# A change to a kernel

A Trainium2 kernel in Tile. Each change is traced through the code before it is run; then its result is given, and at the end why.

## The inputs

From the reference program:

~~~python
D_MODEL = 1024
BATCH = 1
SEQ = 256
DEPTH = 2
CTX_LEN = 256
GRID_W = 64
MLA_HEADS = 8
QK_NOPE_DIM = 64
QK_ROPE_DIM = 32
QK_HEAD_DIM = QK_NOPE_DIM + QK_ROPE_DIM
V_HEAD_DIM = 64
Q_LORA_RANK = 256
KV_LORA_RANK = 128
MLA_OUT = MLA_HEADS * V_HEAD_DIM
CONV_DIM = 512
CONV_K = 3
IN_SPLITS = [Q_LORA_RANK,
             Q_LORA_RANK + KV_LORA_RANK,
             Q_LORA_RANK + KV_LORA_RANK + QK_ROPE_DIM,
             Q_LORA_RANK + KV_LORA_RANK + QK_ROPE_DIM + CONV_DIM,
             Q_LORA_RANK + KV_LORA_RANK + QK_ROPE_DIM + 2 * CONV_DIM]
D_IN = Q_LORA_RANK + KV_LORA_RANK + QK_ROPE_DIM + 3 * CONV_DIM
KV_COL_START = Q_LORA_RANK
KV_COL_END = Q_LORA_RANK + KV_LORA_RANK + QK_ROPE_DIM
MIX_WIDTH = MLA_OUT + CONV_DIM
D_FF = 2816
N_MOD = 9
ROPE_BASE = 10000.0
EPS = 1e-6
Q_BLOCK = 128
ATTN_SCALE = 1.0 / math.sqrt(QK_HEAD_DIM)
DEPTH_2 = 1
D_MIX = D_MODEL
ML_HEADS = 4
ML_HEAD_DIM = 128
ML_WIDTH = ML_HEADS * ML_HEAD_DIM
HG_HEADS = 4
CONV_W = 3
def setup_inputs(seed=0):
    out = dict(first_inputs(seed))
    for name, value in second_inputs(seed + 1).items():
        if name != "x":
            out[name + "_2"] = value
    return out
def setup_inputs(seed=0):
    import zlib
    import numpy as np
    out = dict(_drawn_inputs(seed))
    spreads = {}
    factors = {'ctx': 3.245,
     'b_ada': 3.037,
     'q_norm_w': 8.0,
     'kv_norm_w': 8.0,
     'norm1_w_2': 2.976,
     'mlstm_norm_w_2': 14.704,
     'hgrn_lb_logits_2': 8.0,
     'hgrn_norm_w_2': 3.113,
     'norm2_w_2': 6.541}
    for name, (base, spread) in spreads.items():
        noise = np.random.default_rng([zlib.crc32(name.encode()), seed]).standard_normal(out[name].shape)
        drawn = base * np.exp(spread * noise) if base else spread * noise
        out[name] = __import__('jax').numpy.asarray(drawn.astype(out[name].dtype))
    for name, factor in factors.items():
        out[name] = (out[name] * factor).astype(out[name].dtype)
    return out
~~~

## The kernel

This version passes the check below. Parts that the changes do not touch are left out, as marked.

~~~python
import math
from collections import deque
from contextlib import ExitStack
import numpy as np
import concourse.bass as bass
import concourse.tile as tile
from concourse import mybir
F32 = mybir.dt.float32
F32R = mybir.dt.float32r
I32 = mybir.dt.int32
U8 = mybir.dt.uint8
AF = mybir.ActivationFunctionType
# ... lines 13 to 15 left out
P = 128
T = 256
D = 1024
KD = 8
FF = 2816
NF = 22
# ... lines 22 to 25 left out
CHUNKS = [(0, 6), (6, 12), (12, 18), (18, 22)]
CTX = slice(0, T)
LAT = slice(T, 2 * T)
ALL = slice(0, 2 * T)
BOTH = [(CTX, 0), (LAT, 1)]
# ... lines 31 to 36 stand in the diff
    def __init__(self):
        self.cols, self.at, self.n = [], {}, 0
    def add(self, name, a):
        a = np.ascontiguousarray(a, np.float32)
        assert a.shape[0] == P
        self.at[name] = (self.n, a.shape[1])
        self.cols.append(a)
        self.n += a.shape[1]
    def array(self):
        return np.concatenate(self.cols, axis=1)
def _ktiles(w):
    K, M = w.shape
# ... lines 49 to 57 stand in the diff
    ar = (t // 64).astype(np.float32)[None, :] * inv[:, None]
    ac = (t % 64).astype(np.float32)[None, :] * inv[:, None]
    cos = np.concatenate([np.cos(ar), np.cos(ar), np.cos(ac), np.cos(ac)], axis=0)
    sin = np.concatenate([-np.sin(ar), np.sin(ar), -np.sin(ac), np.sin(ac)], axis=0)
    return cos.astype(np.float32), sin.astype(np.float32)
_SWAP = np.concatenate([np.arange(8, 16), np.arange(0, 8), np.arange(24, 32), np.arange(16, 24)])
def _layout(a):
    a = {k: np.asarray(v) for k, v in a.items()}
    out = {}
    out["xT"] = np.ascontiguousarray(
        np.concatenate([a["ctx"][0], a["x"][0]], axis=0).T.reshape(KD, P, 2 * T))
    out["c2T"] = np.ascontiguousarray(a["ctx_2"][0].T.reshape(KD, P, T))
    pk = _Pack()
    out["cc"] = np.concatenate([np.stack([_fm(a["c_ctx"]), _fm(a["c"][0])], axis=2).reshape(P, 16),
                                np.stack([_fm(a["c_ctx_2"]), _fm(a["c_2"][0])], axis=2).reshape(P, 16)], axis=1)
    pk.add("ident", np.eye(P, dtype=np.float32))
    pk.add("norm_w", _fm(a["norm_w"]))
    pk.add("b_ada", _fm(a["b_ada"]))
# ... lines 76 to 81 left out
    rope = np.zeros((P, T), np.float32)
# ... lines 83 to 85 left out
    pk.add("b_mod", _fm(a["b_mod_2"]))
    pk.add("norm1_w", _fm(a["norm1_w_2"]))
    pk.add("norm2_w", _fm(a["norm2_w_2"]))
    pk.add("final2_w", _fm(a["final_norm_w_2"]))
    gb = a["mlstm_gate_b_2"][0].reshape(4, 4)
    pk.add("gate_b", np.concatenate([np.tile(gb[i], 8) for i in (0, 2, 1, 3)])[:, None])
    pk.add("mconv", _fm(a["mlstm_conv_w_2"]))
    pk.add("mnorm", _fm(a["mlstm_norm_w_2"]))
    pk.add("hnorm", _fm(a["hgrn_norm_w_2"]))
    pk.add("fconv", _fm(a["ffn_conv_w_2"]))
    s, t = np.arange(P)[:, None], np.arange(P)[None, :]
    pk.add("tri", np.concatenate([np.where(s > t, BIG, 0.0), np.where(s < t, BIG, 0.0)], axis=1))
    out["pk"] = pk.array()
# ... lines 99 to 105 stand in the diff
            out[f"wfo{n}{i}"] = _ktiles(a[f"w_ffn{n}_out"][i])
        w = a["w_in"][i]
        kpe = w[:, 384:416]
        w = np.concatenate([w[:, 256:384], kpe, kpe, kpe, kpe[:, _SWAP], w[:, :256], w[:, 416:]], axis=1)
        out[f"win{i}"] = _ktiles(w)
        u = a["w_uq"][i].reshape(256, 8, 96)
        u = np.concatenate([u, u[:, :, 64:][:, :, _SWAP]], axis=2).reshape(256, 1024)
        out[f"wuq{i}"] = np.ascontiguousarray(u.reshape(2, P, 2, 4, P).transpose(2, 1, 3, 0, 4))
        kv = a["w_ukv"][i].reshape(128, 8, 128)
        out[f"wukv{i}"] = np.ascontiguousarray(
            np.concatenate([kv[:, :, :64].reshape(128, 512), kv[:, :, 64:].reshape(128, 512)], axis=1))
# ... lines 117 to 123 stand in the diff
    h = w[:, 2064:]
    out["w2"] = _ktiles(np.concatenate(
        [g, h[:, :512], h[:, 512:1536], w[:, 512:1024], w[:, :512], w[:, 1536:2048], h[:, 2048:]], axis=1))
    out["w2v"] = np.stack([_moving(h[:, 1536:2048]), _moving(w[:, 1024:1536])])
    out["wo2"] = _ktiles(a["w_out_2"][0])
    w = a["w_up_2"][0]
    out["wup"] = np.stack([_ktiles(w[:, :FF]), _ktiles(w[:, FF:])], axis=1)
    out["wdn"] = _ktiles(a["w_down_2"][0])
    return out, pk.at
class Trunk:
    def __init__(self, ctx, tc, aps, at):
        self.tc, self.nc, self.a, self.at = tc, tc.nc, aps, at
        pool = lambda name, bufs, **k: ctx.enter_context(tc.tile_pool(name=name, bufs=bufs, **k))
        self.cp = pool("cp", 1)
        self.xp = pool("xp", 8)
        self.ap = pool("ap", 21)
        self.wr = pool("wr", 5)
        self.ws = pool("ws", 4)
        self.tmp = pool("tmp", 8)
# ... lines 143 to 149 stand in the diff
        self.ones = self.cp.tile([P, T], F32, name="ones")
# ... lines 151 to 157 stand in the diff
        nc.sync.dma_start(out=self.pk[:, :n], in_=self.a["pk"][:, :n])
        self.ident = self.col("ident", 0, P)
        return lambda: nc.sync.dma_start(out=self.pk[:, n:], in_=self.a["pk"][:, n:])
    def col(self, name, i=0, n=1):
        o, _ = self.at[name]
        return self.pk[:, o + i:o + i + n]
    def ps(self, tag="B"):
        return self.pp.tile([P, 512], F32, tag=tag, name="ps", bufs={"A": 4, "B": 2, "O": 1}[tag])
    def next_ps(self):
        self.turn += 1
        return "OAB"[self.turn % 3]
    def slot(self, shape, dt=F32, name="a", tag="a"):
        return self.ap.tile([P] + list(shape), dt, tag=tag, name=name, **({"bufs": 4} if tag == "e" else {}))
    def pair(self, tag="a"):
        return self.slot([2, 512], F32R, "pr", tag)
    def tb(self, n=512, name="tb"):
        return self.tmp.tile([P, n], F32, tag="t", name=name)
    def ub(self, name="ub"):
        return self.tmp.tile([P, 512], F32, tag="u", name=name, bufs=2)
    def sm(self, n, name="sm"):
        return self.small.tile([P, n], F32, tag="s", name=name)
    def acc(self):
        return self.accp.tile([P, 512], F32, tag="acc", name="acc")
    def raw(self, src, shape, tag="wr"):
        t = (self.wr if tag == "wr" else self.ap).tile([P] + list(shape), F32, tag=tag, name="wr")
        self.nc.sync.dma_start(out=t, in_=src)
        return t
    def weight(self, src, a, b, pool=False):
        return self.split_w(self.raw(src, [a, b]), a, b, pool)
    def split_w(self, raw, a, b, pool=False, tag="ws"):
        nc = self.nc
        w = (self.ws if tag == "ws" else self.ap).tile([P, 2, a, b], F32R, tag=tag, name="ws")
        nc.scalar.copy(w[:, 0], raw)
        (nc.gpsimd if pool else nc.vector).tensor_tensor(out=w[:, 1], in0=raw, in1=w[:, 0], op=ALU.subtract)
# ... lines 192 to 197 left out
        mm(ps, sh, mh, start=start, stop=False)
        mm(ps, sh, ml, start=False, stop=False)
        mm(ps, sl, mh, start=False, stop=stop)
    def proj(self, h, w, sl, tag="B", hsl=None):
        ps = self.ps(tag)
# ... lines 203 to 207 left out
    def proj_n(self, h, ws, sls, tags):
        pss = [self.ps(t) for t in tags]
        n = len(h)
        for sl in sls:
            for k0, k1 in ((0, n - 5), (n - 5, n)):
                order = [(k, i) for k in range(k0, k1) for i in range(len(ws))]
                for k, i in order if k0 == 0 else sorted(order, key=lambda o: o[1]):
# ... lines 215 to 217 left out
        return pss
    def silu_c(self, name):
        nc = self.nc
        c32 = self.cp.tile([P, 2 * KD + 30], F32, name="c32_" + name)
        nc.vector.memset(c32, 0.0)
# ... lines 223 to 233 stand in the diff
            ps = box["ps"]
            for k, wt in zip((k0, k0 + 1), wts):
                for j in range(4):
                    nc.tensor.matmul(ps[32 * j:32 * j + 32], c32[:, 2 * k:2 * k + 32], wt[:, j, :],
                                     start=k == 0, stop=k == KD - 1)
            if k0 < KD - 2:
                return
# ... lines 241 to 249 stand in the diff
        while self.done < n and self.queue:
            self.done += 1
            load, piece = self.queue.popleft()
            piece(self.loaded.popleft() if self.loaded else load("wr"))
# ... lines 254 to 290 stand in the diff
            nc.scalar.activation(acc[:, sl], src[:, sl], AF.Square, scale=w)
        else:
            sq = self.tb(512, "sq")
            nc.scalar.activation(sq[:, sl], src[:, sl], AF.Square, scale=w)
            (nc.gpsimd if pool else nc.vector).tensor_tensor(out=acc[:, sl], in0=acc[:, sl], in1=sq[:, sl],
                                                             op=ALU.add)
    def rsqrt_small(self, ms, n):
# ... lines 298 to 303 left out
        for _ in range(3):
# ... lines 305 to 308 left out
    def rsmall(self, acc, n, sl):
        nc = self.nc
        c0, c1 = sl.start // P, sl.stop // P
        nt = c1 - c0
        ps = self.ps("A")
        for c in range(c0, c1):
            nc.tensor.matmul(ps[:, c - c0:c - c0 + 1], acc[:, c * P:c * P + P], self.ones[:, 0:1],
# ... lines 316 to 319 left out
    def spread(self, r, nt, sl):
        nc = self.nc
        dg = self.tb(512, "dg")
        nc.vector.tensor_tensor(out=dg[:, :nt * P].rearrange("p (c t) -> p c t", t=P),
                                in0=self.ident.unsqueeze(1).to_broadcast([P, nt, P]),
                                in1=r.unsqueeze(2).to_broadcast([P, nt, P]), op=ALU.mult)
        pr = self.ps("A")
        nc.tensor.matmul(pr[:, sl], self.ones[:, 0:P], dg[:, :nt * P], start=True, stop=True)
        return pr
    def rstat(self, acc, n, sl):
        return self.spread(self.rsmall(acc, n, sl), (sl.stop - sl.start) // P, sl)
    def modulate(self, h, x, r, A, sh, k, sl, s):
# ... lines 332 to 335 left out
        nc.scalar.activation(h[k][:, 0, sl], t[:, sl], AF.Identity, bias=sh[:, k, s:s + 1])
        nc.vector.scalar_tensor_tensor(out=h[k][:, 1, sl], in0=t[:, sl], scalar=sh[:, k, s:s + 1],
                                       in1=h[k][:, 0, sl], op0=ALU.add, op1=ALU.subtract)
    def norms(self, x, A, sh, streams, each=None, bg=0, pre=None):
        acc = self.acc()
        if len(streams) > 1:
            self.ahead(bg)
        h, todo = [], []
        for i, (sl, s) in enumerate(streams):
            for m in range(KD):
                if each:
                    each(m, sl, s)
                self.sumsq(acc, x[m], sl, m == 0, pool=len(streams) > 1)
                if pre and i == len(streams) - 1 and m == 3:
                    self.pre = [self.weight(src, KD, P) for src in pre]
                    self.ahead(bg)
                if todo:
                    h.append(self.pair())
                    todo.pop(0)()
            r = self.rstat(acc, D, sl)
            todo = [lambda k=k, r=r, sl=sl, s=s: self.modulate(h, x, r, A, sh, k, sl, s) for k in range(KD)]
            if i == len(streams) - 1:
                self.bg(bg)
        for f in todo:
            if len(h) < KD:
                h.append(self.pair())
            f()
        return h
    def residual(self, ps, x, gate, m, streams):
        for sl, s in streams:
            self.nc.vector.scalar_tensor_tensor(out=x[m][:, sl], in0=ps[:, sl], scalar=gate[:, m, s:s + 1],
                                                in1=x[m][:, sl], op0=ALU.mult, op1=ALU.add)
    def down_group(self, src, k0, nk, m0, nm, pool=False):
        return self.split_w(self.raw_group(src, k0, nk, m0, nm), nm * nk, P, pool)
    def raw_group(self, src, k0, nk, m0, nm):
        raw = self.wr.tile([P, nm * nk, P], F32, tag="wr", name="wr")
        self.nc.sync.dma_start(out=raw.rearrange("p (m k) c -> p m k c", k=nk),
                               in_=src[m0:m0 + nm, :, k0:k0 + nk, :].rearrange("m p k c -> p m k c"))
        return raw
    def down(self, x, acts, w, j, m, sl, gate, streams, tag=None, hsl=None):
        ps = self.proj(acts, w[:, :, j:j + len(acts), :], sl, tag or self.next_ps(), hsl)
        self.residual(ps, x, gate, m, streams)
    def tail(self, x, acts, src, k0, gate, hsl=None, pool=False):
        nk = len(acts)
        nm = KD // nk
        ws = []
        for g in range(nk):
            if 2 * g < nk:
                w = self.down_group(src, k0, nk, nm * g, nm, pool)
                ws += [w[:, :, nk * i:nk * i + nk] for i in range(nm)]
            else:
                raw = self.raw_group(src, k0, nk, nm * g, nm)
                for i in range(0, nm, 4 // nk):
                    w = self.split_w(raw[:, nk * i:nk * i + 4], 4, P, pool, "a")
# ... lines 390 to 396 stand in the diff
                n = ups(f)
                up(f, acts[f - c0:f - c0 + n])
# ... lines 399 to 415 stand in the diff
            n = len(out)
            ws = self.pre if f == 0 else [self.weight(wi[f, u], KD, P) for u in range(2)]
            if f == 0 and self.begun:
                pss, self.begun = self.begun, None
                for ps, w in zip(pss, ws):
                    for k in range(4, KD):
                        self.mm3(ps, w[:, 0, k, :], w[:, 1, k, :], h[k][:, 0], h[k][:, 1], False, k == KD - 1)
            else:
                pss = self.proj_n(h, ws, [s[0] for s in streams] if f == 0 else [sl],
                                  ["A", "A", "B", "B"] if n == 2 else ["AAB"[f % 3]] * 2)
            for i, a in enumerate(out):
                sg = self.tb(512, "sg")
                nc.scalar.activation(sg[:, sl], pss[2 * i][:, sl], AF.Silu)
                nc.vector.tensor_tensor(out=sg[:, sl], in0=sg[:, sl], in1=pss[2 * i + 1][:, sl], op=ALU.mult)
                self.split(sg[:, sl], a, sl)
        return self.ffn(x, sl, lambda f: 2 if f == 0 else 1, up, wo, gate, streams, bg)
    def small_norm(self, src, n, nw, sl):
        nc = self.nc
        acc = self.acc()
        for i, s in enumerate(src):
            self.sumsq(acc, s, sl, i == 0)
        r = self.rstat(acc, n, sl)
        out = []
        for i, s in enumerate(src):
# ... lines 440 to 444 left out
            out.append(pr)
        return out
    def rope(self, ps, out):
        nc = self.nc
        rp = self.col("rope", 0, T)
        t = self.tb(512, "rp")
# ... lines 451 to 457 stand in the diff
        streams = BOTH if full else ONLY_LAT
        W = lambda j: self.weight(win[j], KD, P)
        conv = []
        cw = self.col("conv_w", 12 * li, 12)
        s0 = 0 if full else 1
        v3 = lambda t: t.rearrange("p (s t) -> p s t", t=T)[:, s0:]
        def conv_tile(j):
            gc = self.proj(h, W(8 + j), osl)
            u = self.ub("cu")
# ... lines 467 to 469 left out
            y = self.ub("cy")
# ... lines 471 to 473 left out
            for tap, o, i in ((0, slice(1, T), slice(0, T - 1)), (2, slice(0, T - 1), slice(1, T))):
                nc.vector.scalar_tensor_tensor(out=v3(y)[:, :, o], in0=v3(u)[:, :, i],
                                               scalar=cw[:, 4 * tap + j:4 * tap + j + 1], in1=v3(y)[:, :, o],
                                               op0=ALU.mult, op1=ALU.add)
            yield
            gb = self.proj(h, W(4 + j), osl)
            nc.vector.tensor_tensor(out=y[:, osl], in0=y[:, osl], in1=gb[:, osl], op=ALU.mult)
# ... lines 481 to 487 stand in the diff
                yield from conv_tile(j)
            for g in range(4):
                w = self.down_group(wo, 4, 4, 2 * g, 2)
# ... lines 491 to 497 stand in the diff
                next(fill, None)
        lat = self.slot([2, 512], name="lat", tag="e")
        lat2 = self.slot([2, 512], name="lat2", tag="e")
        ws = self.pre
        if full:
# ... lines 503 to 510 left out
        for i, cq in enumerate(cqs):
            nc.scalar.copy(lat2[:, i, osl], cq[:, osl])
        step()
        kvn, = self.small_norm([lat[:, 0]], 128, self.col("kv_norm_w", li, 1), ALL)
        cqn = self.small_norm([lat2[:, 0], lat2[:, 1]], 256, self.col("q_norm_w", 2 * li, 2), osl)
        step()
        wkv = self.weight(self.a[f"wukv{li}"].rearrange("p (k m) -> p k m", m=512), 2, 512)
        kt, qt, vt = [], [], []
        for j in range(4):
            ps = self.ps("A")
            jj = slice(P * j, P * j + P)
            self.mm3(ps, wkv[:, 0, 0, jj], wkv[:, 1, 0, jj], kvn[:, 0], kvn[:, 1], True, True)
            k2 = self.slot([2, 512], name="kt")
            for o in range(2):
                nc.scalar.copy(k2[0:64, o], ps[64 * o:64 * o + 64])
                nc.gpsimd.tensor_copy(k2[64:96, o], krot[64:96])
                kt.append(k2[:, o])
        step()
        for j in range(4):
            ps = self.ps("A")
            jj = slice(P * j, P * j + P)
# ... lines 532 to 535 left out
            vt.append(v2[:, j % 2])
        for hd in range(HEADS):
            if hd % 4 == 0:
                wq = self.weight(self.a[f"wuq{li}"][hd // 4].rearrange("p h k m -> p (h k) m"), KD, P)
# ... lines 540 to 546 left out
            qt.append(q)
        att, pos = [], {}
        units = [(pr, tq) for pr in range(4) for tq in range(0 if full else 2, 4)]
        def weights(pr, tq):
            n = (2 if tq < 2 else 4) * P
            pes = []
            for hd in (2 * pr, 2 * pr + 1):
                S = self.ps("A")
# ... lines 555 to 560 left out
                nc.scalar.activation(pe[:, :n], S[:, :n], AF.Exp, bias=st[:, 1:2], scale=ATTN_SCALE,
# ... lines 562 to 565 left out
                pes.append(pe)
            return pes
        def apply(pr, tq, pes):
# ... lines 569 to 574 left out
            for o, pe in enumerate(pes):
                pt = self.ps("A")
# ... lines 577 to 583 left out
                pts.append(s)
# ... lines 585 to 594 left out
            att.append(a)
        pes = weights(*units[0])
        for i, u in enumerate(units):
            step(1 if full else 2)
# ... lines 599 to 602 left out
        for g in range(2):
            w = self.down_group(wo, 0, 2, 4 * g, 4)
            for i in range(4):
                self.down(x, att[:2], w, 2 * i, 4 * g + i, osl, gate, streams)
        return self.tail(x, att[2:], wo, 2, gate)
    def start(self):
# ... lines 609 to 611 left out
        for m in range(KD):
            t = self.xp.tile([P, 512], F32, tag="x", name="x")
            nc.sync.dma_start(out=t, in_=self.a["xT"][m])
            x.append(t)
# ... lines 616 to 619 left out
    def first_vector(self, half, v, tag):
        nc = self.nc
        mod, A = self.mod[0], self.A[0]
        fs = slice(4 * half, 4 * half + 4)
        ps = self.pp.tile([P, 256], F32, tag="G", name="pg", bufs=1) if tag == "G" else self.ps(tag)
        for q in range(4):
            wt = self.raw(self.a["wstart"][half, v, q].rearrange("p k j n -> p (k j) n"), [8, P], "a")
            for k in range(2):
                for j in range(4):
                    nc.tensor.matmul(ps[32 * j:32 * j + 32, :P], self.c32[:, 4 * q + 2 * k:4 * q + 2 * k + 32],
                                     wt[:, 4 * k + j], start=q + k == 0, stop=q + k == 4)
        tr = self.tmp.tile([P, 256], F32, tag="g", name="gtr", bufs=1)
        nc.vector.transpose(out=tr[:, :P], in_=ps[:, :P])
        tr = tr[:, :P].rearrange("p (f i) -> p f i", i=32)
        nc.vector.tensor_tensor(
            out=mod[:, v, fs], in0=tr[:, :, 0:2],
            in1=self.col("b_ada", 8 * v + 4 * half, 4).unsqueeze(2).to_broadcast([P, 4, 2]), op=ALU.add)
        if v:
            self.gain(A[:, 0, fs], mod[:, 1, fs], self.col("norm_w", 4 * half, 4))
    def first_norm(self, x):
        acc = self.acc()
        self.first_vector(0, 1, "G")
        self.first_vector(0, 0, "O")
        for m in range(KD):
            self.sumsq(acc, x[m], ALL, m == 0)
        r = self.rstat(acc, D, ALL)
        wi = self.a["wfi10"]
        self.pre = [self.weight(wi[f, u], KD, P) for f in range(2) for u in range(2)]
        h = [self.pair() for _ in range(KD)]
        def half(k0):
            for k in range(k0, k0 + 4):
                for sl, s in BOTH:
                    self.modulate(h, x, r, self.A[0][:, 0], self.mod[0][:, 0], k, sl, s)
        half(0)
        self.begun = [self.ps(t) for t in "AABB"]
        for k in range(4):
            for i, (ps, w) in enumerate(zip(self.begun, self.pre)):
                if (k, i) == (2, 0):
                    self.first_vector(1, 1, "G")
# ... lines 659 to 661 left out
        half(4)
        return h
    def layers(self):
        nc = self.nc
        x, h = self.start()
# ... lines 667 to 683 stand in the diff
            self.sumsq(acc, x[k], CTX, k == 0)
        rc = self.sm(2, "rc")
        nc.vector.tensor_copy(rc, self.rsmall(acc, D, CTX))
        return x, each, rc
    def lower_bound(self):
        nc = self.nc
        l0, l1 = self.col("lb", 0, 8), self.col("lb", 8, 8)
        c1 = self.cp.tile([P, 8], F32, name="c1")
# ... lines 692 to 699 left out
        nc.vector.tensor_tensor(out=c1, in0=e1, in1=mx, op=ALU.mult)
        nc.vector.tensor_scalar(out=c1, in0=c1, scalar1=1.0 - 2.0 ** -23, scalar2=0.5, op0=ALU.min, op1=ALU.mult)
        self.c1 = c1
    def dwconv(self, y, ps, name, stride, j, lat, ctx=None):
        nc = self.nc
        w = lambda dy, dx: self.col(name, (3 * (dy + 1) + dx + 1) * stride + j)
        sl = slice(ctx.start if ctx else lat.start, lat.stop)
        nc.scalar.activation(y[:, sl], ps[:, sl], AF.Identity, scale=w(0, 0))
        v = lambda t: t[:, lat].rearrange("p (r c) -> p r c", c=64)
        cut = lambda d, n: (slice(max(0, -d), n - max(0, d)), slice(max(0, d), n - max(0, -d)))
        for dy in (0, -1, 1):
            for dx in (0, -1, 1):
                if dy == 0 and dx == 0:
                    continue
# ... lines 714 to 725 left out
    def head_out(self, ss, ht, gates, nw, out):
# ... lines 727 to 732 left out
        for hd in range(4):
            pt = self.ps("A")
# ... lines 735 to 741 left out
            nc.scalar.activation(out[hd][:, 0], g, AF.Copy, scale=nwh[:, hd:hd + 1])
            nc.vector.scalar_tensor_tensor(out=out[hd][:, 1], in0=g, scalar=nwh[:, hd:hd + 1],
                                           in1=out[hd][:, 0], op0=ALU.mult, op1=ALU.subtract)
    def block2(self, x, each, rc):
        nc = self.nc
        tt, stt, ts = nc.vector.tensor_tensor, nc.vector.scalar_tensor_tensor, nc.vector.tensor_scalar
        mm, act = nc.tensor.matmul, nc.scalar.activation
        self.lower_bound()
# ... lines 750 to 757 stand in the diff
        acc, acc2 = self.acc(), self.acc()
        fw = self.col("final_w", 0, 8)
        for m in range(KD):
            each(m, LAT, 1)
            self.sumsq(acc, x[m], LAT, m == 0)
            self.sumsq(acc2, x[m], LAT, m == 0, fw[:, m:m + 1], pool=True)
# ... lines 764 to 770 stand in the diff
        for i, a_ in enumerate((acc, acc2)):
            for c in range(2):
                mm(ps[:, 2 * i + c:2 * i + c + 1], a_[:, T + c * P:T + c * P + P], self.ones[:, 0:1],
                   start=True, stop=True)
        ms = self.sm(4, "ms")
        ts(out=ms, in0=ps[:, 0:4], scalar1=1.0 / D, scalar2=None, op0=ALU.mult)
        ts(out=ms[:, 0:2], in0=ms[:, 0:2], scalar1=EPS, scalar2=None, op0=ALU.add)
# ... lines 778 to 780 left out
        tt(out=dg.rearrange("p (c t) -> p c t", t=P), in0=self.ident.unsqueeze(1).to_broadcast([P, 4, P]),
           in1=rr.unsqueeze(2).to_broadcast([P, 4, P]), op=ALU.mult)
        pr = self.ps("A")
        mm(pr, self.ones[:, 0:P], dg, start=True, stop=True)
        for k in range(KD):
            t = self.tb(512, "nt")
            stt(out=t[:, LAT], in0=x[k][:, LAT], scalar=fA[:, k, 1:2], in1=pr[:, LAT], op0=ALU.mult, op1=ALU.mult)
            act(h[k][:, 0, LAT], t[:, LAT], AF.Identity, bias=mod[:, 0, k, 1:2])
            stt(out=h[k][:, 1, LAT], in0=t[:, LAT], scalar=mod[:, 0, k, 1:2], in1=h[k][:, 0, LAT],
                op0=ALU.add, op1=ALU.subtract)
        for k in range(KD):
            stt(out=x[k][:, LAT], in0=x[k][:, LAT], scalar=fw[:, k:k + 1], in1=pr[:, CTX], op0=ALU.mult, op1=ALU.mult)
        b2 = Block2(self, x)
        first = self.proj_n(h, ws, [CTX, LAT], "AABB")
        b2.gates(first[0])
        for i in range(8):
            b2.z(first[i + 1] if i < 3 else self.proj(h, W(5 + i), ALL), i // 4, i % 4)
# ... lines 798 to 804 left out
        W = lambda j, pool=False: self.weight(self.a["w2"][j], KD, P, pool)
        def values(which):
            pv = []
            def part(q):
# ... lines 809 to 811 left out
                for kk in range(2):
                    hk = h[2 * q + kk]
                    for j in range(4):
                        jj = slice(j * P, j * P + P)
# ... lines 816 to 820 left out
        mk = [lambda hd=hd: b2.mk_(self.proj(h, W(13 + hd, True), ALL, "A"), hd) for hd in range(4)]
        mq = [lambda hd=hd: b2.mq_(self.proj(h, W(17 + hd), LAT, "A"), hd) for hd in range(4)]
        mo = [lambda hd=hd: b2.mo_(self.proj(h, W(21 + hd), LAT, "A"), hd) for hd in range(4)]
        hg = [lambda hd=hd: b2.hg_(self.proj(h, W(25 + hd), LAT, "A"), hd) for hd in range(4)]
        lv = [lambda i=i: b2.level(i) for i in range(9)]
# ... lines 826 to 833 stand in the diff
        def out_h(g):
            w = self.down_group(wo2, 4, 4, 2 * g, 2)
            for i in range(2):
                self.down(x, b2.mix[4:], w, 4 * i, 2 * g + i, LAT, mod[:, 2], ONLY_LAT, "A", hl)
# ... lines 838 to 844 left out
        mo[1]()
        b2.finish_h()
        b2.mlstm1(2)
        mo[2]()
# ... lines 849 to 866 stand in the diff
            if n == 2:
                pss = self.proj_n(h, ws, [LAT], "AABB")
            else:
                pss = [self.proj(h, w, LAT, "AAB"[f % 3]) for w in ws]
            for i, a in enumerate(out):
                ys = []
                for gu in range(2):
                    y = self.tb(512, "y")
                    self.dwconv(y, pss[2 * i + gu], "fconv", 44, 22 * gu + f + i, LAT)
                    ys.append(y[:, LAT])
                act(ys[0], ys[0], AF.Silu)
                tt(out=ys[0], in0=ys[0], in1=ys[1], op=ALU.mult)
                self.split(ys[0], a, LAT)
        each = self.ffn(x, LAT, lambda f: 2 if f == 0 else 1, up, self.a["wdn"], mod[:, 5], ONLY_LAT, pool=8)
        acc = self.acc()
        for m in range(KD):
            each(m, LAT, 1)
            self.sumsq(acc, x[m], LAT, m == 0)
        r = self.rstat(acc, D, LAT)
        fw = self.col("final2_w", 0, 8)
        for m in range(KD):
# ... lines 888 to 892 left out
class Block2:
    def __init__(self, t, x):
        self.t, self.nc, self.c1 = t, t.nc, t.c1
        self.mh, self.hh = [u[:, CTX] for u in x[:4]], [u[:, CTX] for u in x[4:]]
        self.ssm, self.ssh = (t.cp.tile([P, 8], F32, name=n) for n in ("ssm", "ssh"))
        self.hq = t.slot([4, T], name="hq")
        self.kc, self.kl, self.bc, self.bl = ([None, None] for _ in range(4))
# ... lines 900 to 902 left out
    def gates(self, pg):
# ... lines 904 to 906 left out
        gb = t.col("gate_b")
        H, F, B = slice(0, 64), slice(0, 32), slice(32, 64)
        gi, gf = t.slot([2, 512], name="gi"), t.slot([2, 512], name="gf")
        ig, bs, lf, l2 = gi[:, 0], gi[:, 1], gf[:, 0], gf[:, 1]
        act(ig[H], pg[0:64], AF.Identity, bias=gb[0:64])
        act(lf[H], pg[64:128], AF.Identity, bias=gb[64:128])
        act(l2[H], lf[H], AF.Abs)
        act(l2[H], l2[H], AF.Tanh, scale=0.5)
        act(l2[H], l2[H], AF.Ln, scale=0.5, bias=0.5)
# ... lines 916 to 918 left out
        for src, dst, op in ((lf, bs, ALU.add), (a, mx, ALU.max)):
            if op == ALU.max:
                tt(out=a[H], in0=ig[H], in1=bs[H], op=ALU.subtract)
            for r, parts in ((F, [(src[F, CTX], dst[F, CTX], dst[F, T - 1:T]), (src[F, LAT], dst[F, LAT], None)]),
                             (B, [(rv(src, CTX), rv(dst, CTX), dst[B, 0:1]), (rv(src, LAT), rv(dst, LAT), None)])):
                init = 0.0
                for s, o, nxt in parts:
                    if op == ALU.max:
                        scan(out=o, data0=s, data1=s, initial=init, op0=op, op1=op)
                    else:
                        scan(out=o, data0=t.ones[r, :T], data1=s, initial=init, op0=ALU.mult, op1=op)
# ... lines 930 to 934 left out
        pc = t.ps("A")
# ... lines 936 to 942 left out
        act(self.cols[:, 256:], pc[:, 256:384], AF.Exp, scale=-1.0)
    def twice_silu(self, out, src):
        th = self.t.tb(512, "th")[:, :src.shape[-1]]
        self.nc.scalar.activation(th, src, AF.Tanh, scale=0.5)
# ... lines 947 to 949 left out
    def z(self, ps, d, hd):
        t, nc = self.t, self.nc
        if hd == 0:
            self.kc[d], self.kl[d] = t.slot([4, T], name="kc"), t.slot([4, T], name="kl")
            self.nc1 = t.sm(4, "nc1")
            nc.vector.tensor_scalar(out=self.nc1, in0=self.c1[:, 4 * d:4 * d + 4], scalar1=-1.0, scalar2=None,
                                    op0=ALU.mult)
        th = t.tb(512, "th")
        nc.scalar.activation(th, ps, AF.Tanh, scale=0.5)
# ... lines 959 to 970 left out
    def ctx(self, d):
        t, nc = self.t, self.nc
        ek, eq = t.slot([4, T], name="ek", tag="e"), t.slot([4, T], name="eq", tag="e")
        last = T - 1 if d == 0 else 0
        for hd in range(4):
            nc.scalar.activation(ek[:, hd], self.bc[d][:, hd], AF.Exp, scale=-1.0,
                                 bias=self.bc[d][:, hd, last:last + 1])
# ... lines 978 to 986 left out
            ps = t.ps("A")
# ... lines 988 to 1024 left out
        for half in range(2):
            ps = t.ps("A")
# ... lines 1027 to 1055 left out
        po = t.ps("A")
# ... lines 1057 to 1091 left out
    def mlstm1(self, hd):
# ... lines 1093 to 1096 left out
        S = [t.ps("A"), t.ps("A")]
# ... lines 1098 to 1102 left out
        for d in range(2):
            row = 32 * d + hd
# ... lines 1105 to 1121 left out
            for s in range(2):
                cs = slice(0, T) if s == fs else slice(s * P, s * P + P)
# ... lines 1124 to 1126 left out
    def mlstm2(self, hd):
        t, nc = self.t, self.nc
        tt, stt, ts = nc.vector.tensor_tensor, nc.vector.scalar_tensor_tensor, nc.vector.tensor_scalar
# ... lines 1130 to 1140 left out
        for q in range(2):
            for d in range(2):
                row = 32 * d + hd
# ... lines 1144 to 1159 left out
        for _ in range(4):
# ... lines 1161 to 1177 left out
    arrays, at = _layout(inputs)
# ... lines 1179 to 1189 left out
~~~

## The check

Each version is built for the chip and then run in the instruction-level simulator with its race detector on. The run must end, and the outputs must be finite and agree with the reference within bounds. A version can fail by a data race, a semaphore race, a deadlock, NaN or inf, wrong values, a read of memory that it has not written, or a refusal by the build. The simulator fills memory that was never written with NaN and refuses most reads of bytes that still belong to an earlier tile. Tile gives a tile its slot at its first write; tiles of one tag take their slots in the order in which the code first writes them, while other ready work may be reordered; a deadlock over slots is found when the kernel is built.

## Change 1, to the kernel above

~~~diff
--- before.py
+++ after.py
@@ -31,6 +31,9 @@
 ONLY_LAT = [(LAT, 1)]
 ONLY_CTX = [(CTX, 0)]
 BIG = 1e30
+PE_VECS = [(0, 2), (0, 7), (0, 8), (1, 4), (2, 1), (2, 2), (2, 3), (2, 4), (2, 5)]
+DVE_VECS = [(0, 3, 2), (0, 4, 2), (0, 5, 2), (0, 6, 2), (1, 0, 2), (1, 1, 2), (1, 2, 2), (1, 3, 2),
+            (1, 5, 1), (1, 6, 1), (1, 7, 1), (1, 8, 1), (2, 0, 2)]
 def _fm(v):
     return np.moveaxis(np.asarray(v).reshape(-1, P), 1, 0)
 class _Pack:
@@ -49,9 +52,11 @@
     return np.ascontiguousarray(w.reshape(K // P, P, M // P, P).transpose(2, 1, 0, 3))
 def _moving(w):
     return np.ascontiguousarray(w.reshape(4, 2, P, 512).transpose(0, 2, 1, 3))
-def _gemv(w, nv):
-    w = w.reshape(8, P, nv, 8, 4, 32)
-    return np.ascontiguousarray(w.transpose(2, 0, 1, 4, 3, 5))
+def _gemv(w):
+    return w.reshape(8, P, 8, 4, 32).transpose(0, 1, 3, 2, 4)
+def _gemv_rows(w, rows):
+    w = w.reshape(8, P, 2, 512)
+    return (w.transpose(2, 0, 1, 3) if rows == 2 else w.transpose(0, 2, 1, 3)).reshape(8, 2, P, 512)
 def _rope_tables():
     t = np.arange(T)
     inv = (10000.0 ** (-np.arange(0, 16, 2, dtype=np.float64) / 16)).astype(np.float32)
@@ -99,7 +104,6 @@
     lev = [((s ^ t) >= h) & ((s ^ t) < 2 * h) for h in (32, 16, 8, 4, 2, 1)] + [s == t]
     out["msk"] = np.ascontiguousarray(np.stack(lev, axis=1).astype(np.float32))
     for i in range(2):
-        out[f"wada{i}"] = _gemv(a["w_ada"][i], 9)
         for n in (1, 2):
             w = a[f"w_ffn{n}_in"][i]
             out[f"wfi{n}{i}"] = np.stack([_ktiles(w[:, :FF]), _ktiles(w[:, FF:])], axis=1)
@@ -117,7 +121,9 @@
         out[f"wo{i}"] = _ktiles(a["w_out"][i])
     w = a["w_ada"][0][:, :2 * D].reshape(4, 2, P, 2, 2, 4, 4, 32)
     out["wstart"] = np.ascontiguousarray(w.transpose(4, 3, 0, 2, 1, 6, 5, 7)).reshape(2, 2, 4, P, 2, 4, P)
-    out["wmod"] = _gemv(a["w_mod_2"][0], 6)
+    vec = lambda li, v: (a["w_ada"][li] if li < 2 else a["w_mod_2"][0])[:, v * D:v * D + D]
+    out["wvp"] = np.stack([_gemv(vec(li, v)) for li, v in PE_VECS])
+    out["wvd"] = np.stack([_gemv_rows(vec(li, v), rows) for li, v, rows in DVE_VECS])
     w = a["w_in_2"][0]
     g = w[:, 2048:2064].reshape(D, 4, 4)
     g = np.concatenate([np.tile(g[:, i], (1, 8)) for i in (0, 2, 1, 3)], axis=1)
@@ -143,7 +149,7 @@
         self.accp = pool("accp", 2)
         self.small = pool("small", 24)
         self.pp = pool("pp", 4, space=PSUM)
-        self.turn, self.done = 0, 8
+        self.turn, self.done, self.done2 = 0, 0, 0
         nc = self.nc
         self.cc = self.cp.tile([P, 32], F32, name="cc")
         nc.sync.dma_start(out=self.cc, in_=aps["cc"])
@@ -151,7 +157,7 @@
         nc.vector.memset(self.ones, 1.0)
         self.pk = self.cp.tile([P, aps["pk"].shape[1]], F32, name="pk")
         self.msk = self.cp.tile([P, 7, P], U8, name="msk")
-        self.queue, self.loaded = deque(), deque()
+        self.queue, self.loaded, self.queue2, self.loaded2 = deque(), deque(), deque(), deque()
     def constants(self):
         nc = self.nc
         n = self.at["lb"][0]
@@ -223,11 +229,11 @@
         o = 16 * (name == "c2")
         nc.scalar.activation(c32[:, :2 * KD], self.cc[:, o:o + 16], AF.Silu)
         return c32
-    def modvec(self, c32, w, v, bias, out, then=None):
+    def modvec(self, c32, w, bias, out, then):
         nc = self.nc
         box = {}
         def load(k0, tag):
-            return [self.raw(w[v, k].rearrange("p j f i -> p j (f i)"), [4, 256], tag) for k in (k0, k0 + 1)]
+            return [self.raw(w[k].rearrange("p j f i -> p j (f i)"), [4, 256], tag) for k in (k0, k0 + 1)]
         def piece(k0, wts):
             if k0 == 0:
                 box["ps"] = self.pp.tile([P, 256], F32, tag="G", name="pg", bufs=1)
@@ -241,9 +247,9 @@
             tr = self.tmp.tile([P, 256], F32, tag="g", name="gtr", bufs=1)
             nc.vector.transpose(out=tr, in_=ps)
             nc.vector.tensor_tensor(
-                out=out, in0=tr.rearrange("p (f i) -> p f i", i=32)[:, :, 0:2], in1=bias().unsqueeze(2).to_broadcast([P, 8, 2]), op=ALU.add)
-            if then:
-                then()
+                out=out, in0=tr.rearrange("p (f i) -> p f i", i=32)[:, :, 0:2],
+                in1=bias().unsqueeze(2).to_broadcast([P, 8, 2]), op=ALU.add)
+            then()
         for k in range(0, KD, 2):
             self.queue.append((lambda tag, k=k: load(k, tag), lambda wts, k=k: piece(k, wts)))
     def bg(self, n):
@@ -254,37 +260,79 @@
     def ahead(self, n):
         for load, _ in list(self.queue)[len(self.loaded):max(n - self.done, 0)]:
             self.loaded.append(load("a"))
+    def modvec2(self, c32, w, rows, bias, out, then):
+        nc = self.nc
+        box = {}
+        def load(i):
+            ts = [self.ub("gw") for _ in range(2)]
+            for j, t in enumerate(ts):
+                nc.sync.dma_start(out=t, in_=w[i, j])
+            return ts
+        def piece(i, wts):
+            i0 = i % 4 if rows == 2 else i
+            if i0 == 0:
+                box["acc"] = [self.acc() for _ in range(2)]
+            for j, wt in enumerate(wts):
+                for a, k, row in ([(0, 2 * i0 + j, 0), (1, 2 * i0 + j, 1)] if rows == 2 else [(j, i, 1)]):
+                    acc, c = box["acc"][a], c32[:, 2 * k + row:2 * k + row + 1]
+                    if k == 0:
+                        nc.vector.tensor_scalar(out=acc, in0=wt, scalar1=c, scalar2=None, op0=ALU.mult)
+                    else:
+                        nc.vector.scalar_tensor_tensor(out=acc, in0=wt, scalar=c, in1=acc, op0=ALU.mult, op1=ALU.add)
+        def total(half):
+            ps = self.pp.tile([P, 256], F32, tag="G", name="pg", bufs=1)
+            for a, acc in enumerate(box["acc"]):
+                for f in range(4):
+                    c = 2 * f + a if rows == 2 else 4 * a + f
+                    nc.tensor.matmul(ps[:, c:c + 1], acc[:, f * P:f * P + P], self.ones[:, 0:1], start=True, stop=True)
+            o = out[:, 4 * half:4 * half + 4] if rows == 2 else out
+            n = 8 // rows
+            nc.vector.tensor_tensor(out=o, in0=ps[:, 0:8].rearrange("p (f r) -> p f r", r=rows),
+                                    in1=bias()[:, 4 * half:4 * half + n].unsqueeze(2).to_broadcast([P, n, rows]),
+                                    op=ALU.add)
+            if half or rows == 1:
+                then()
+        for i in range(8):
+            self.queue2.append((lambda i=i: load(i), lambda wts, i=i: piece(i, wts)))
+            if i == 7 or (i == 3 and rows == 2):
+                self.queue2.append((None, lambda wts, i=i: total(i // 4 if rows == 2 else 0)))
+    def bg2(self, n, last):
+        while self.done2 < n and self.queue2:
+            self.done2 += 1
+            load, piece = self.queue2.popleft()
+            if load is None:
+                piece(None)
+                continue
+            wts = self.loaded2.popleft() if self.loaded2 else load()
+            piece(wts)
+            for load, _ in list(self.queue2)[:min(2, last - self.done2)]:
+                if load is not None:
+                    self.loaded2.append(load())
+                    break
     def modulations(self):
         nc = self.nc
         self.c32 = c32 = self.silu_c("c")
-        c32b = self.silu_c("c2")
-        self.mod, self.A = [], []
-        for li in range(2):
-            mod = self.cp.tile([P, 9, KD, 2], F32, name=f"mod{li}")
-            A = self.cp.tile([P, 3, KD, 2], F32, name=f"A{li}")
-            self.mod.append(mod)
-            self.A.append(A)
-            for v in range(0 if li else 2, 9):
-                def then(v=v, li=li, mod=mod, A=A):
-                    if v % 3 == 1:
-                        self.gain(A[:, v // 3], mod[:, v], self.col("norm_w", 24 * li + 8 * (v // 3), 8))
-                    if v in (2, 8):
-                        nc.vector.tensor_scalar(out=mod[:, v], in0=mod[:, v], scalar1=0.5, scalar2=None, op0=ALU.mult)
-                self.modvec(c32, self.a[f"wada{li}"], v, lambda v=v, li=li: self.col("b_ada", 72 * li + 8 * v, 8),
-                            mod[:, v], then)
-        mod = self.cp.tile([P, 6, KD, 2], F32, name="mod2")
-        A = self.cp.tile([P, 2, KD, 2], F32, name="A2")
-        self.mod.append(mod)
-        self.A.append(A)
-        for v in range(6):
-            def then(v=v, mod=mod, A=A):
+        cs = [c32, c32, self.silu_c("c2")]
+        self.mod = [self.cp.tile([P, n, KD, 2], F32, name=f"mod{i}") for i, n in enumerate((9, 9, 6))]
+        self.A = [self.cp.tile([P, n, KD, 2], F32, name=f"A{i}") for i, n in enumerate((3, 3, 2))]
+        def vec(li, v, rs, add):
+            out = self.mod[li][:, v, :, rs]
+            def then():
                 if v % 3 == 1:
-                    self.gain(A[:, v // 3], mod[:, v], self.col("norm1_w" if v == 1 else "norm2_w", 0, 8))
-            self.modvec(c32b, self.a["wmod"], v, lambda v=v: self.col("b_mod", 8 * v, 8), mod[:, v], then)
+                    w = (self.col("norm_w", 24 * li + 8 * (v // 3), 8) if li < 2 else
+                         self.col("norm1_w" if v == 1 else "norm2_w", 0, 8))
+                    self.gain(self.A[li][:, v // 3, :, rs], out, w)
+                if li < 2 and v in (2, 8):
+                    nc.vector.tensor_scalar(out=out, in0=out, scalar1=0.5, scalar2=None, op0=ALU.mult)
+            add(lambda: self.col("b_ada", 72 * li + 8 * v, 8) if li < 2 else self.col("b_mod", 8 * v, 8), out, then)
+        for i, (li, v) in enumerate(PE_VECS):
+            vec(li, v, slice(0, 2), lambda *a, i=i, li=li: self.modvec(cs[li], self.a["wvp"][i], *a))
+        for i, (li, v, rows) in enumerate(DVE_VECS):
+            vec(li, v, slice(2 - rows, 2),
+                lambda *a, i=i, li=li, rows=rows: self.modvec2(cs[li], self.a["wvd"][i], rows, *a))
     def gain(self, out, scale, w):
-        self.nc.vector.scalar_tensor_tensor(out=out, in0=scale, scalar=1.0,
-                                            in1=w.unsqueeze(2).to_broadcast([P, w.shape[1], 2]), op0=ALU.add,
-                                            op1=ALU.mult)
+        self.nc.vector.scalar_tensor_tensor(out=out, in0=scale, scalar=1.0, in1=w.unsqueeze(2).to_broadcast(out.shape),
+                                            op0=ALU.add, op1=ALU.mult)
     def sumsq(self, acc, src, sl, first, w=1.0, pool=False):
         nc = self.nc
         if first:
@@ -390,7 +438,7 @@
                     ws += [w[:, :, nk * j:nk * j + nk] for j in range(4 // nk)]
         return lambda m, sl, s: self.down(x, acts, ws[m], 0, m, sl, gate, [(sl, s)], hsl=hsl)
     def ffn(self, x, sl, ups, up, wo, gate, streams, bg=(0, 0), pool=0):
-        pend, f, n0 = [], 0, self.done
+        pend, f, n0, d0 = [], 0, self.done, self.done2
         for c0, c1 in CHUNKS:
             acts = [self.pair("e" if i < 2 else "a") for i in range(c1 - c0)]
             while f < c1:
@@ -399,17 +447,16 @@
                 f += n
                 while len(pend) >= max(c1 - f + 1, 1):
                     pend.pop(0)()
-                if c0 == 0:
-                    self.bg(n0 + (bg[0] - n0) * f / c1)
-                else:
-                    self.bg(bg[0] + (bg[1] - bg[0]) * (f - CHUNKS[1][0]) / (NF - CHUNKS[1][0]))
+                self.bg(n0 + (bg[0] - n0) * f / CHUNKS[0][1])
+                f0 = CHUNKS[0][1] if n0 < bg[0] else 0
+                self.bg2(min(d0 + (bg[1] - d0) * max(f - f0, 0) / (NF - 2 - f0), bg[1]), bg[1])
             if c1 == NF:
                 return self.tail(x, acts, wo, c0, gate, pool=pool)
             def one(m, c0=c0, c1=c1, acts=acts):
                 w = self.weight(wo[m, :, c0:c1, :], c1 - c0, P, m < pool)
                 self.down(x, acts, w, 0, m, sl, gate, streams)
             pend = [lambda m=m, one=one: one(m) for m in range(KD)]
-    def swiglu(self, x, h, wi, wo, gate, streams, bg):
+    def swiglu(self, x, h, wi, wo, gate, streams, bg=(0, 0)):
         nc = self.nc
         sl = slice(streams[0][0].start, streams[-1][0].stop)
         def up(f, out):
@@ -451,7 +498,7 @@
         nc.vector.tensor_tensor(out=t[64:96, :T], in0=ps[64:96, LAT], in1=rp[64:96], op=ALU.mult)
         nc.vector.tensor_tensor(out=t[64:96, T:], in0=ps[96:128, LAT], in1=rp[96:128], op=ALU.mult)
         nc.vector.tensor_tensor(out=out[64:96, LAT], in0=t[64:96, :T], in1=t[64:96, T:], op=ALU.add)
-    def mixer(self, li, x, h, gate, full, bg):
+    def mixer(self, li, x, h, gate, full):
         nc = self.nc
         win, wo = self.a[f"win{li}"], self.a[f"wo{li}"]
         osl = ALL if full else LAT
@@ -481,7 +528,6 @@
             c = self.pair("e" if j < 2 else "a")
             self.split(y[:, osl], c, osl)
             conv.append(c)
-            self.bg(bg[0])
             yield
         def beneath():
             for j in range(4):
@@ -491,7 +537,6 @@
                 for i in range(2):
                     self.down(x, conv, w, 4 * i, 2 * g + i, osl, gate, streams, "B")
                     yield
-                self.bg(bg[0] + (bg[1] - bg[0]) * (g + 1) / 4)
         fill = beneath()
         def step(n=1):
             for _ in range(n):
@@ -667,17 +712,17 @@
         (m0, m1, m2), (A0, A1, A2) = self.mod, self.A
         w = lambda n: (self.a[f"wfi{n}"], self.a[f"wfo{n}"])
         up = lambda n: [self.a[f"wfi{n}"][f, u] for f in range(2) for u in range(2)]
-        each = self.swiglu(x, h, *w("10"), m0[:, 2], BOTH, (12, 20))
-        h = self.norms(x, A0[:, 1], m0[:, 3], BOTH, each, 25, [self.a["win0"][j] for j in range(4)])
-        each = self.mixer(0, x, h, m0[:, 5], True, (26, 32))
-        h = self.norms(x, A0[:, 2], m0[:, 6], BOTH, each, 37, up("20"))
-        each = self.swiglu(x, h, *w("20"), m0[:, 8], BOTH, (38, 44))
-        h = self.norms(x, A1[:, 0], m1[:, 0], BOTH, each, 49, up("11"))
-        each = self.swiglu(x, h, *w("11"), m1[:, 2], BOTH, (50, 56))
-        h = self.norms(x, A1[:, 1], m1[:, 3], BOTH, each, 61, [self.a["win1"][j] for j in range(4)])
-        each = self.mixer(1, x, h, m1[:, 5], False, (62, 68))
-        h = self.norms(x, A1[:, 2], m1[:, 6], ONLY_LAT, each, 72, up("21"))
-        each = self.swiglu(x, h, *w("21"), m1[:, 8], ONLY_LAT, (74, 80))
+        each = self.swiglu(x, h, *w("10"), m0[:, 2], BOTH, (4, 40))
+        h = self.norms(x, A0[:, 1], m0[:, 3], BOTH, each, 8, [self.a["win0"][j] for j in range(4)])
+        each = self.mixer(0, x, h, m0[:, 5], True)
+        h = self.norms(x, A0[:, 2], m0[:, 6], BOTH, each, 12, up("20"))
+        each = self.swiglu(x, h, *w("20"), m0[:, 8], BOTH, (12, 80))
+        h = self.norms(x, A1[:, 0], m1[:, 0], BOTH, each, 16, up("11"))
+        each = self.swiglu(x, h, *w("11"), m1[:, 2], BOTH, (16, 126))
+        h = self.norms(x, A1[:, 1], m1[:, 3], BOTH, each, 20, [self.a["win1"][j] for j in range(4)])
+        each = self.mixer(1, x, h, m1[:, 5], False)
+        h = self.norms(x, A1[:, 2], m1[:, 6], ONLY_LAT, each, 24, up("21"))
+        each = self.swiglu(x, h, *w("21"), m1[:, 8], ONLY_LAT)
         acc = self.acc()
         for k in range(KD):
             nc.sync.dma_start(out=x[k][:, CTX], in_=self.a["c2T"][k])
@@ -750,8 +795,7 @@
         mod, A = self.mod[2], self.A[2]
         raw = self.raw(self.a["msk"], [7, P])
         nc.vector.tensor_copy(self.msk, raw)
-        self.bg(80)
-        self.ahead(84)
+        self.ahead(28)
         h = [self.pair() for _ in range(KD)]
         pc = self.spread(rc, 2, CTX)
         W = lambda j: self.weight(self.a["w2"][j], KD, P)
@@ -764,7 +808,7 @@
             self.modulate(h, x, pc, A[:, 0], mod[:, 0], m, CTX, 0)
             if m == 3:
                 ws = [W(j) for j in (0, 5, 6, 7)]
-        self.bg(84)
+        self.bg(28)
         fA = self.cp.tile([P, KD, 2], F32, name="fA")
         tt(out=fA, in0=A[:, 0], in1=fw.unsqueeze(2).to_broadcast([P, KD, 2]), op=ALU.mult)
         ps = self.ps("A")
@@ -826,8 +870,7 @@
         v0, v1 = values(0), values(1)
         order = [v0[0], lv[0], mk[0], v0[1], lv[1], mk[1], v0[2], lv[2], mk[2], v0[3], lv[3], mk[3],
                  v1[0], lv[4], mq[0], lv[5], v1[1], lv[6], mq[1], v1[2], lv[7], mq[2], lv[8], v1[3], mq[3]]
-        for i, f in enumerate(order):
-            self.bg(84 + i // 3)
+        for f in order:
             f()
         hl = slice(0, T)
         wo2 = self.a["wo2"]
@@ -849,18 +892,18 @@
         b2.mlstm2(1)
         mo[3]()
         b2.mlstm1(3)
-        self.ahead(92)
+        self.ahead(32)
         out_h(0)
         b2.mlstm2(2)
         out_h(1)
         b2.mlstm2(3)
         out_h(2)
         out_h(3)
-        self.bg(92)
+        self.bg(32)
         b2.finish_m()
         wup = self.a["wup"]
         h = self.norms(x, A[:, 1], mod[:, 3], ONLY_LAT, self.tail(x, b2.mix[:4], wo2, 0, mod[:, 2], hl),
-                       96, pre=[wup[f, u] for f in range(2) for u in range(2)])
+                       36, pre=[wup[f, u] for f in range(2) for u in range(2)])
         def up(f, out):
             n = len(out)
             ws = self.pre if f == 0 else [self.weight(wup[f, u], KD, P, True) for u in range(2)]
~~~

### Trace

1. The diff, hunk by hunk.
- `PE_VECS` lists 9 vectors and `DVE_VECS` 13 (nine with rows 2, four with rows 1).
- `_gemv` loses `nv`, `_gemv_rows` is new, and `wada`/`wmod` become `wvp`/`wvd`.
- `done` starts at 0. `done2`, `queue2` and `loaded2` are new.
- `modvec` takes one vector's weights and still uses PSUM tag "G" (`bufs=1`).
- `modvec2`/`bg2` are new: tag "u" loads (2 slots), `accp` tag "acc" (2 slots), and one "G" tile per `total`.
- `modulations` and `gain` are rewritten for row slices.
- `ffn` paces `bg` and `bg2` with new formulas; `mixer` loses its `bg` calls.
- `layers` and `block2` get new counts.

2. Shapes of the data. `_gemv_rows` with rows 2 gives (2,8,P,512), reshaped to (8,2,P,512): index i = 4·half + k/2, j = k%2. `piece` uses k = 2·(i%4)+j, which agrees. With rows 1 it gives (8,2,P,512) by (k, half), and `piece` uses `(j, i, 1)`, which agrees. All entries have one shape, so the stack is legal.

3. Totals. With rows 2, column c = 2f+a is viewed as `(f r)` with r=2, giving [P,4,2] against `out[:, 4*half:4*half+4]`. With rows 1, c = 4a+f gives [P,8,1]. Each matmul starts and stops its own column, so nothing accumulates across columns. The vector add has one PSUM input. `gain` broadcasts w to `out.shape`, [P,8,2], [P,4,2] or [P,8,1]. These close.

4. Queue lengths. `queue` holds 9·4 = 36 entries. `queue2` holds, per rows-2 vector, 8 loads and 2 totals = 10, and per rows-1 vector 9. Four vectors give 40, four more 80, then 4·9+10 gives 126. These match the second numbers 40, 80 and 126. The first numbers 4, 8, 12, …, 36 are vector boundaries of `queue`, so the intended plan leaves no "G" tile open while `bg2` runs.

5. Do rows-1 vectors leave an unwritten column that is read? They are (1,5) to (1,8), used by `mixer(1, …, False)` and by calls with `ONLY_LAT`, which read `s:s + 1` with s=1. No printed line reads column 0 of these.

6. Does the code hold to the plan of step 4? The old `bg` call stood under `if c0 == 0`. The new one is `self.bg(n0 + (bg[0] - n0) * f / CHUNKS[0][1])`, run at every f with no bound, and `bg` is `while self.done < n and self.queue`. First `ffn`: n0 = 0, bg[0] = 4, divisor 6.
- f=2: 1.33, done 2. f=4: 2.67, done 3. f=5: 3.33, done 4. f=6: 4, done 4.
- f=7: 4.67, done 5, so vector (0,7) opens here.
- f=8: 6; f=10: 7; f=11: 8; f=13: 9; f=14: 10; f=16: 11; f=17: 12.
- f=19: 12.67, done 13. f=20: 13.33, done 14. f=22: 14.67, done 15.
So the count overshoots to 15, and pieces of `modvec` mix with `bg2`.

7. `bg2` in the same `ffn`: f0 = 6 and the argument is 40·(f−6)/14, capped at 40. f=7 gives 3 entries, f=8 6, f=10 12, f=11 15, f=13 20, f=18 35, f=19 38, f=20 40. Totals are entries 5, 10, …, 40.

8. Is the first mixing fatal? At f=8 entry 5 writes a new "G" tile while (0,7)'s tile is open until piece 8 at f=11. Pieces 7 and 8 need "wr" tiles and `c32`, and no line makes them wait for the total or its `acc` tiles. Other ready work may pass the waiting total, so the tile can close. Pieces 9 to 12 similarly close by f=17, with totals in between. This place only delays.

9. The last mixing. Piece 13 at f=19 is k0=0 of `PE_VECS[3]` = (1,4) and runs `box["ps"] = self.pp.tile([P, 256], F32, tag="G", name="pg", bufs=1)`. Its tile is written by pieces 13 to 16, and only piece 16 (k0=6) passes `if k0 < KD - 2: return` to the transpose. This `ffn` ends at done 15. At f=20 entry 40, `total(1)` of vector (0,6), asks for another "G" tile. That is code after piece 13, so the single slot belongs to (1,4)'s tile until piece 16 has run and been transposed.

10. Where does piece 16 come? The next calls are `norms(..., 8, ...)`: `ahead(8)` slices `[0:max(8-15,0)]`, empty, and `bg(8)` does nothing because done is 15. `mixer` has no `bg` now. `norms(..., 12, ...)` likewise does nothing. The second `ffn` has n0 = 15 and bg[0] = 12, so the argument falls below 15. Only `norms(x, A1[:, 0], …, 16, …)` calls `ahead(16)`, which loads piece 16's weights with tag "a", and `bg(16)`, which runs it.

11. Can piece 16 move ahead of everything else, as in step 8? Its load writes "a" tiles, and tiles of one tag get their first write in code order. Before them stand the `h` pairs of the first `norms`, made by `slot([2, 512], …, "a")` and first written by `modulate`. That needs `r = self.rstat(acc, D, sl)`.

12. Can that `acc` be written? `accp` has 2 slots. Both are held by the two tiles of (0,6)'s second half from `box["acc"] = [self.acc() for _ in range(2)]`, whose last readers are the matmuls of `total(1)`, entry 40. The `acc` of `norms` follows them under the same tag and waits for one to be released.

13. The circle: `total(1)` of (0,6) waits for the "G" slot; the slot waits for piece 16 of (1,4); piece 16's weights wait behind the `h` pairs on tag "a"; those wait for the `acc` of `norms`; that waits for `total(1)`. Moreover `m0[:, 6]` for the second `norms` also comes from this total. Reordering cannot break it, since every link is a slot, the code order of first writes on one tag, or a data dependency.

14. Remaining places, briefly. `gw` tiles of tag "u" share 2 slots with `cu`/`cy` of the mixer, which starts after all 40 entries are traced. The third `ffn` would start with done 16, a vector boundary. In the last two `ffn` calls `bg=(0, 0)` makes both arguments no greater than the counts already done, so nothing runs.

15. Weighing. Layouts, shapes and counts close. The unbounded pacing of `bg` leaves a "G" tile open from f=19 past the end of the first `ffn`, and the total at f=20 then stands in a closed circle of slots on every schedule. The forecast is a deadlock over slots, found when the kernel is built, before any value is computed.

Verdict before the run: it deadlocks (chance of passing: 4 in 100).

### Result

The version deadlocked.

~~~text
DeadlockException: Deadlock detected!
Tile pg_2836 (needed by I-2837, InstMatmult from kernel.py::287) is waiting for a slot of tag 'G' of pool 'pp' (bufs=1); all of that tag's slots are held by pg_2694.
Tile acc_3066 (needed by I-3081, InstActivation from kernel.py::339) is waiting for a slot of tag 'acc' (without tag= or offset=, a tile's tag is its name) of pool 'accp' (bufs=2); all of that tag's slots are held by acc_2703, acc_2704.
Tile ws_3321 (needed by I-3322, InstTensorCopy from kernel.py::196) is waiting for a slot of tag 'ws' (without tag= or offset=, a tile's tag is its name) of pool 'ws' (bufs=4); all of that tag's slots are held by ws_3042, ws_3306, ws_3311, ws_3316.
Tile wr_3911 (needed by I-3912, InstDMACopy from kernel.py::189) is waiting for a slot of tag 'wr' (without tag= or offset=, a tile's tag is its name) of pool 'wr' (bufs=5); all of that tag's slots are held by wr_3319, wr_3677, wr_3779, wr_3814, wr_3855.
If the tiles on a line above must be live at the same time, raise bufs= for their tag or give some of them another tag.
  line 1228, in kernel: with tile.TileContext(nc) as tc:
~~~

## Trying a fix

Steps 6 and 9 to 13 found it: `pg_2694` is the open tile of (1,4), `pg_2836` the one `total(1)` needs, `acc_2703` and `acc_2704` its inputs, and `acc_3066` the `acc` of `norms`. The repair must stop `bg` at `bg[0]`, a vector boundary.

~~~diff
--- before.py
+++ after.py
@@ -448,5 +448,5 @@
                 while len(pend) >= max(c1 - f + 1, 1):
                     pend.pop(0)()
-                self.bg(n0 + (bg[0] - n0) * f / CHUNKS[0][1])
+                self.bg(min(n0 + (bg[0] - n0) * f / CHUNKS[0][1], bg[0]))
                 f0 = CHUNKS[0][1] if n0 < bg[0] else 0
                 self.bg2(min(d0 + (bg[1] - d0) * max(f - f0, 0) / (NF - 2 - f0), bg[1]), bg[1])
~~~

The first `ffn` now stops at 4, with the vector closed before `bg2` starts at f=7. Later `ffn` calls start at 12, 16 and 24 and run no `bg` piece, so every "G" tile closes before the next total. The new risk is that `ahead` now really loads four entries, eight "a" tiles, in `norms` and at `ahead(32)` in `block2`, where left-out lines also use that tag. The earlier version held ten such tiles in `norms`, so passing is likely. Chance of passing: 85 in 100.

The patched version passed the check.

The run confirms that the build closes and the values hold; the patched version was not run on a chip. The cap cures the fault. It gives up only the overshoot past `bg[0]`, which the counts in `layers` never asked for. The forecast's "12, 16 and 24" leaves out the `ffn` of `block2`, which starts at 36 and also runs no piece. `bg2` already has its cap, so no other place needs one.

## Why change 1 failed

The deciding rules are one slot for tag "G", from `bufs=1` in the code, and first writes of one tag in code order, from the check's text. Before the change, `if c0 == 0` kept the `bg[0]` formula to the first chunk, and a second formula ended at `bg[1]`. An open "G" tile was then harmless, since `bg2` and its `total` did not exist.

On a chip. The build stops while the instructions are being ordered, so no program exists and nothing reaches a chip.

The trace in hindsight. Steps 6, 7, 9 and 12 decided it: recounted, piece 13 comes at f=19, entry 40 at f=20, and the loop ends at 15. Step 11's queue on tag "a" rests on printed lines but is not in the message, whose "ws" and "wr" lines step 13 does not name; they are likely consequences. The patched version passed with the one cap, so the first fault hid no second one from the check.

To carry over. When a pacing formula loses the branch or range that bounded it and two queues share a one-slot tag, run the count to the loop's last trip and look for a tile that is left open in that slot. Such a tile is fatal if the work that closes it waits, through slots, data or an imposed order (a manual schedule, a barrier, a control-flow block), for work of the other queue that needs the same slot; otherwise, as in step 8, it only delays.
